# A change to a kernel

A Trainium2 kernel in raw Bass. Each change is traced through the code before it is run; then its result is given, and at the end why.

## The inputs

From the reference program:

~~~python
D_MODEL = 1024
BATCH = 1
SEQ = 512
DEPTH = 2
GRID_W = 64
CTX_LEN = 256
Q_BLOCK = 128
ROPE_BASE = 10000.0
EPS = 1e-6
NEG_INF = -1e30
MLA_HEADS = 8
MLA_Q_RANK = 256
MLA_KV_RANK = 128
MLA_NOPE = 64
MLA_ROPE = 32
MLA_V = 64
SWA_HEADS = 8
SWA_KV_HEADS = 2
SWA_DIM = 64
SWA_WINDOW = 128
NA_HEADS = 8
NA_DIM = 64
NA_KH = 8
NA_KW = 16
GQA_HEADS = 4
GQA_KV_HEADS = 2
GQA_DIM = 128
D_FF = 2816
CONV_W = 3
EVEN_MLA_IN = MLA_Q_RANK + MLA_KV_RANK + MLA_ROPE
EVEN_SWA_IN = (SWA_HEADS + 2 * SWA_KV_HEADS) * SWA_DIM
EVEN_IN = EVEN_MLA_IN + EVEN_SWA_IN
EVEN_MIX = MLA_HEADS * MLA_V + SWA_HEADS * SWA_DIM
ODD_NA_IN = 3 * NA_HEADS * NA_DIM
ODD_GQA_IN = (GQA_HEADS + 2 * GQA_KV_HEADS) * GQA_DIM
ODD_IN = ODD_NA_IN + ODD_GQA_IN
ODD_MIX = NA_HEADS * NA_DIM + GQA_HEADS * GQA_DIM
kernel_name = 'hybrid_mla_swa_natten_gqa_convffn_prefix'
~~~

The reference program's inputs, by name, type and shape:

~~~text
x: float32 [1, 512, 1024]
c: float32 [1, 1024]
ctx: float32 [1, 256, 1024]
c_ctx: float32 [1024]
ada_w: float32 [2, 1024, 6144]
ada_b: float32 [2, 6144]
pre_mix_g: float32 [2, 1024]
post_mix_g: float32 [2, 1024]
pre_ffn_g: float32 [2, 1024]
post_ffn_g: float32 [2, 1024]
ffn_up: float32 [2, 1024, 5632]
ffn_conv_w: float32 [2, 3, 2816]
ffn_conv_b: float32 [2, 2816]
ffn_down: float32 [2, 2816, 1024]
even_w_in: float32 [1, 1024, 1184]
even_w_out: float32 [1, 1024, 1024]
mla_q_norm_g: float32 [1, 256]
mla_w_uq: float32 [1, 256, 768]
mla_kv_norm_g: float32 [1, 128]
mla_w_ukv: float32 [1, 128, 1024]
swa_sink: float32 [1, 8]
odd_w_in: float32 [1, 1024, 2560]
odd_w_out: float32 [1, 1024, 1024]
na_rpb: float32 [1, 8, 15, 31]
gqa_q_g: float32 [1, 128]
gqa_k_g: float32 [1, 128]
~~~

## The kernel

This version passes the check below. Parts that the changes do not touch are left out, as marked.

~~~python
import math
from collections import namedtuple
from contextlib import ExitStack
import concourse.bass as bass
import numpy as np
from concourse import mybir
P = 128
D = 1024
LAT, CTX = 512, 256
ROWS = LAT + CTX
LT, NT = LAT // P, ROWS // P
KC = D // P
GRID_W = 64
EPS = 1e-6
NEG = -1e30
Q_RANK, KV_RANK, ROPE_D, NOPE = 256, 128, 32, 64
MLA_IN = Q_RANK + KV_RANK + ROPE_D
MLA_D = NOPE + ROPE_D
# ... lines 19 to 43 left out
def run_loop(eng, first, last, body, chain=None, growth=0):
# ... lines 45 to 57 left out
class Attention:
    def __init__(self, name, heads, d, dv, tiles, mix_chunk, pairs, behind=None):
# ... lines 60 to 63 left out
        self.acols = ROWS if self.full else LAT
        self.units = [self.unit(t) for t in ([0, 4, 1, 5, 2, 3] if self.full else range(LT))]
# ... lines 66 to 72 stand in the diff
        self.first = int(name == "mla")
        follows = {"mla": 2, "na": 3}.get(name, 0)
# ... lines 75 to 82 left out
        for k, (p, u) in enumerate(self.steps):
# ... lines 84 to 88 left out
                r += 1
            elif p + 1 == pairs and u in self.prep_at[:follows]:
# ... lines 91 to 98 stand in the diff
        if self.name == "na":
            return t, (WIN_AT[t] // 8, 2), (WIN_TILES, NT - LT)
# ... lines 101 to 107 left out
    def first_step(self, p):
        return p * self.nu
# ... lines 110 to 119 left out
    _, (a, n), (b, m) = unit
# ... lines 121 to 123 left out
def build(nc, I, C, out):
    fp32, f32r = mybir.dt.float32, mybir.dt.float32r
    ALU, ACT, AX = mybir.AluOpType, mybir.ActivationFunctionType, mybir.AxisListType
    ds = bass.ds
# ... lines 128 to 135 stand in the diff
    ctx = ExitStack()
    with ctx:
# ... lines 138 to 146 left out
        w_raw = sb("w_raw", [P, 2, 2048])
        w_hi, w_lo = sb("w_hi", [P, 2, 2048], f32r), sb("w_lo", [P, 2, 2048], f32r)
        ident = sb("ident", [P, P])
        rope = {w: sb(f"rope{w}", [P, LT, 2, w]) for w in (16, 32, 64)}
# ... lines 151 to 188 left out
        at = [arena_at]
# ... lines 190 to 196 left out
        lat_t = [split(f"latent_{x}", [P, 3, ROWS]) for x in ("hi", "lo")]
        at[0] = at_end
# ... lines 199 to 205 left out
        qt = [plain(ROWS) for _ in range(2)]
        kt = [plain(ROWS) for _ in range(2)]
        xt = [plain(ROWS) for _ in range(2)]
        pe_kt = plain(ROWS)
# ... lines 210 to 214 left out
        q_raw = [plain(NT * P) for _ in range(2)]
        k_raw = [plain(NT * P) for _ in range(2)]
# ... lines 217 to 219 left out
        tmp = [plain(512) for _ in range(2)]
        bias_at = cur[0]
# ... lines 222 to 227 stand in the diff
        cur[0] = G_EL + Y_EL - 2 * NT * P
        x_raw = [plain(NT * P) for _ in range(2)]
# ... lines 230 to 237 left out
        ps = ctx.enter_context(nc.psum_tensor("ps", [P, 8 * 512], fp32))
        def bank(b, n=512, off=0):
            return ps[:, b * 512 + off:b * 512 + off + n]
# ... lines 241 to 245 left out
        w_hi_done, w_lo_done = sem("w_hi_done"), sem("w_lo_done")
        ada_in = [sem("ada_in0"), sem("ada_in1")]
        ada_out = [sem("ada_out0"), sem("ada_out1")]
        mm_done, piece_hi = sem("mm_done"), sem("piece_hi")
        acc_evac = sem("acc_evac")
# ... lines 251 to 263 left out
        kpe_out = sem("kpe_out")
        head_in = [sem("head_in0"), sem("head_in1")]
        v_in = [sem("v_in0"), sem("v_in1")]
# ... lines 267 to 270 left out
        s_done, mx_done, exp_done, rc_done, p_scaled = (sem("s_done"), sem("mx_done"), sem("exp_done"),
# ... lines 272 to 279 left out
        MLA = Attention("mla", 8, MLA_D, 64, NT, 0, 4)
        SWA = Attention("swa", 8, 64, 64, NT, 4, 4, MLA)
        NA = Attention("na", 8, 64, 64, LT, 0, 4)
        GQA = Attention("gqa", 4, 128, 128, LT, 4, 2, NA)
        ATT = [[MLA, SWA], [NA, GQA]]
        head_fills, v_fills = {"mla": 0}, {"mla": 0}
        for prev, a in ((MLA, SWA), (SWA, NA), (NA, GQA)):
            head_fills[a.name] = head_fills[prev.name] + prev.pairs // 2 * prev.load_inc
            v_fills[a.name] = v_fills[prev.name] + prev.pairs // 2 * prev.v_inc
        IN_CHUNKS = [[(0, MLA_IN, range(NT)), (MLA_IN, 512, range(NT)), (MLA_IN + 512, 256, range(NT))],
# ... lines 290 to 295 stand in the diff
        CONSTS = [(band[:, :], C["band"]), (colmask[:, :, :], C["colmask"])]
        CONSTS += [(rope[w][:, :, :, :], C[f"rope{w}"]) for w in rope]
# ... lines 298 to 309 left out
        N0, N1 = ROWT
        accs = [sum(len(c[2]) for c in IN_CHUNKS[l]) for l in range(2)]
# ... lines 312 to 319 stand in the diff
            ("up0", dict(t=ADA_UNITS, mm=2 * FT, w=FT, f=FT)),
            ("down0", dict(mm=FT * N0, w=FT, ev=2 * N0, g=FT)),
# ... lines 322 to 335 left out
        def heads_of(c, nh, d, a=0, b=None):
            return lambda v: v[:, c:c + nh * d].rearrange("p (h d) -> p h d", d=d)[:, :, a:b]
        plain_chunk = dict(n=512, norms=[], gains=[], rope=None)
        IN_SPECS = [
            [dict(n=MLA_IN, norms=[(0, Q_RANK), (Q_RANK, KV_RANK)], gains=[g_mla[:, 0:Q_RANK], g_mla[:, Q_RANK:]],
# ... lines 341 to 374 stand in the diff
                return base("in0", "t") + ADA_IN0[g - ADA_FIRST]
            return base("up0", "t") + g
# ... lines 377 to 379 left out
        def stages_stored(eng, n):
            for s in range(STAGES):
                eng.wait_ge(stage_out[s], 16 * ((n + STAGES - 1 - s) // STAGES))
# ... lines 383 to 435 left out
        def _(sp):
            def raw_free(u):
                at_least(sp, w_lo_done, u - 1)
            def k_unit(u, w, k0, kn, c0, cn):
                raw_free(u)
                v = w.rearrange("(k p) c -> p k c", p=P)
                dst = w_raw[:, u % 2, 0:kn * cn].rearrange("p (k c) -> p k c", c=cn)
                if kn == 1:
                    for a, b in ((0, cn // 2), (cn // 2, cn)):
                        sp.dma_start(dst[:, 0, a:b], v[:, k0, c0 + a:c0 + b]).then_inc(w_in[u % 2], 16)
                else:
                    for a, b in ((0, kn // 2), (kn // 2, kn)):
                        sp.dma_start(dst[:, a:b, :], v[:, k0 + a:k0 + b, c0:c0 + cn]).then_inc(w_in[u % 2], 16)
# ... lines 449 to 453 left out
            def down_unit(layer, k, half, slot, at=0):
                for j in range(2):
                    src = I["ffn_down"][layer][ds((k + j) * P, P), half * 512:(half + 1) * 512]
                    sp.dma_start(w_raw[:, slot, at + j * 512:at + (j + 1) * 512], src)\
                        .then_inc((w_in_late if at else w_in)[slot], 16)
# ... lines 459 to 504 left out
            def base_loads(p):
                at_least(sp, bias_ready, 2 * p)
                for rq in range(8):
                    row = 2 * p * 15 + 7 - rq
# ... lines 509 to 525 stand in the diff
                        for r in range(8):
                            src = bass.AP(values.tensor, values.offset + r * GRID_W * ODD_IN,
                                          [[ODD_IN, HALO], [8 * ODD_IN, WIN_TILES], [1, P]])
                            sp.dma_start(v_win[s][r * HALO:(r + 1) * HALO], src).then_inc(v_in[s], 16)
                        dst = v[:, LT:NT]
                        src = proj[1][LAT:ROWS, p * P + 1024:p * P + 1024 + P].rearrange("(t p) c -> p t c", p=P)
                    else:
                        sp.dma_start(gqa_x[s].rearrange("p (t c) -> p t c", t=LT),
                                     rows(proj[1], (2 * p + 1) * P + 1536, P, LT)).then_inc(v_in[s], 16)
                        dst, src = v, rows(proj[1], p * P + 2048 + 256, P)
                    sp.dma_start(dst, src).then_inc(v_in[s], 16)
                def load(p, s):
                    def put(dst, src):
                        sp.dma_start(dst, src).then_inc(head_in[s], 16)
                    q = q_raw[s].rearrange("p (t c) -> p t c", t=NT)
                    k = k_raw[s].rearrange("p (t c) -> p t c", t=NT)
# ... lines 542 to 562 stand in the diff
                            put(k[:, :, x * 64:(x + 1) * 64], rows(proj[0], p // 2 * 64 + MLA_IN + 512, 64))
                    elif a.name == "na":
# ... lines 565 to 569 left out
                for p in range(a.pairs):
                    s = p % 2
                    if p >= 2:
                        pn, pa, pp = name, a, p - 2
                    elif before is not None:
                        pn, pa = before
                        pp = pa.pairs - 2 + p
# ... lines 577 to 583 stand in the diff
                    load(p, s)
                    sp.wait_ge(pv_done, PV0 + base(pn, "pv") + pa.first_step(pp + 1))
# ... lines 586 to 603 left out
            units = [(I["even_w_in"][0], 4 * n, 4, c, cn) for c, cn, _ in IN_CHUNKS[0] for n in range(2)]
# ... lines 605 to 608 left out
                early_unit(i)
            for n in (2, 3):
# ... lines 611 to 617 stand in the diff
                if n == 6:
                    sp.wait_ge(kpe_out, 16 * NT)
# ... lines 620 to 623 left out
            for layer in range(2):
                names = [("mla", "swa"), ("na", "gqa")][layer]
# ... lines 626 to 632 stand in the diff
                    stages_stored(sp, base("na", "st"))
                head_loads(names[1], ATT[layer][1], (names[0], ATT[layer][0]))
# ... lines 635 to 651 left out
                def up_trip(i):
                    for k in range(2):
                        wait_apart(sp, (w_lo_done, i * 2 + (w_up + 2 + k - 1)))
# ... lines 655 to 661 left out
                for half in range(2):
                    w0 = w_down + half * (FT // 2)
                    def down_trip(i):
                        for k in range(2):
                            wait_apart(sp, (w_lo_done, i * 2 + (w0 + k - 1)))
                            down_unit(layer, i * 4 + 2 * k, half, (w0 + k) % 2)
                    if half:
                        sp.wait_ge(w_lo_done, w0 - 1)
# ... lines 670 to 684 left out
                    if half:
                        sp.wait_ge(w_lo_done, w_down + split_place(17) + 1)
# ... lines 687 to 694 left out
                if layer == 0:
                    w_in1 = base("in1", "w")
                    units = [(I["odd_w_in"][0], 4 * n, 4, c, cn) for c, cn, _ in IN_CHUNKS[1] for n in range(2)]
# ... lines 698 to 711 left out
        def _(pe):
# ... lines 713 to 719 left out
            def ada_mm(i):
                r = ada_round(0, ADA_FIRST + i)
                ring_free(r)
                pe.wait_ge(early_in[i % 3], 32 * (i // 3 + 1))
                for k in range(KC):
                    c = k % GROUPS * GROUP
                    last = mm(bank(6 + r % 2, ADA_COLS)[c:c + GROUP, :], silu[:, k, :], early_raw[i % 3][:, k, :],
                              start=k < GROUPS, stop=k >= KC - GROUPS)
                last.then_inc(t_done, 1)
# ... lines 729 to 760 left out
            def weights(u):
                pe.wait_ge(w_lo_done, u + 1)
# ... lines 763 to 780 left out
                def part(n, t):
                    weights(u + n)
                    turned("norm2", t)
                    unit_mm((u + n) % 2, [t], 4, 512, (act_hi, act_lo), 4 * n, n == 0, n == 1)
# ... lines 785 to 793 left out
            def bank_free(b):
                at_least(pe, acc_evac, last_use[b])
            def unit_mm(slot, tiles, kn, n, lhs, k0, start, stop, wk0=0, after=None, before=None):
                wh = w_hi[:, slot, :]
                wl = w_lo[:, slot, :]
                for b, t in enumerate(tiles):
# ... lines 800 to 805 left out
                    for k in range(kn):
                        rows = slice(t * P, (t + 1) * P)
# ... lines 808 to 813 left out
            def turned_mm(slot, full, n):
                for b in range(4):
# ... lines 816 to 829 left out
                    last.then_inc(mm_done, 1)
            def first_tile(layer, b):
                name = f"in{layer}"
                u = base(name, "w")
                _, cn, tiles = IN_CHUNKS[layer][0]
# ... lines 835 to 838 left out
            def in_projection(layer):
                name = f"in{layer}"
                u, ev = base(name, "w"), base(name, "ev")
                u0 = u
                pe.wait_ge(t_free, base(name, "t"))
                t0 = base(name, "t")
                for ci, (c0, cn, tiles) in enumerate(IN_CHUNKS[layer]):
# ... lines 846 to 863 left out
                    for b in range(len(tiles)):
                        last_use[b] = ev + b + 1
                    if layer and ci == TURNED[layer]:
                        last_use[4:8] = last_use[0:4]
# ... lines 868 to 891 stand in the diff
                def turns(r, left, right):
# ... lines 893 to 903 left out
                def prep(p, i):
                    what, (left, right) = a.preps[i]
                    if a.name == "gqa" and what == "x":
                        pe.wait_ge(v_in[p % 2], v_fills[name] + (p // 2 + 1) * a.v_inc)
# ... lines 908 to 912 left out
                def prep_in(p):
                    pe.wait_ge(head_in[p % 2], head_fills[name] + (p // 2 + 1) * a.load_inc)
                def scores(k):
                    p, u = a.steps[k]
                    s = p % 2
                    t, before, behind = a.units[u]
                    rows = slice(t * P, (t + 1) * P)
                    parts = []
                    for side, (key, n) in enumerate((before, behind)):
                        if n:
                            off = 512 - n * P if side == 0 else 512
                            parts.append((off, n * P, slice(key * P, (key + n) * P)))
                    def out_of(x, off, n):
                        return ps[:, 2 * x * 512 + off:2 * x * 512 + off + n]
                    if a.name == "na":
# ... lines 928 to 931 left out
                        for x in range(2):
                            h = slice(64 * x, 64 * x + 64)
                            mm(out_of(x, 512, CTX), na_q[p][h, rows], na_k[p][h, LAT:ROWS], start=True, stop=True)\
                                .then_inc(s_done, 1)
                        return
                    if a.name == "gqa":
                        for x in range(2):
                            for off, n, keys in parts:
                                last = mm(out_of(x, off, n), (qt, xt)[x][s][:, rows], kt[s][:, keys],
                                          start=True, stop=True)
# ... lines 942 to 958 stand in the diff
                    return both.rearrange("p r (b c) -> p b r c", b=2)
                def on_grid(rows, c0, n):
                    return rows.rearrange("p (r c) -> p r c", c=GRID_W)[:, :, c0:c0 + n]
# ... lines 962 to 968 left out
                def pv(k):
                    p, u = a.steps[k]
                    s, t = p % 2, a.units[u][0]
                    keys = keys_of(a.units[u])
# ... lines 973 to 975 left out
                    if u == 0:
                        pe.wait_ge(v_in[s], v_fills[name] + (p // 2 + 1) * a.v_inc)
# ... lines 978 to 1224 left out
        def _(act):
# ... lines 1226 to 1234 left out
            def split_hi(u, s, n, per=None):
                A(w_hi[:, s, 0:n], w_raw[:, s, 0:n], ACT.Copy).then_inc(w_hi_done, 1)
# ... lines 1237 to 1313 left out
            def first_half(t):
                A(Y[:, t, 0:512], bank(t), ACT.Copy)
                A(bank(t), bank(t), ACT.Square, accum_out=ssy[:, 0, t:t + 1]).then_inc(acc_evac, 1)
            def in_projection(layer, sizes):
                W0 = base(f"in{layer}", "w")
                def split(n):
                    c = n // 2 if n // 2 < len(IN_CHUNKS[layer]) else n - 1
                    tiles = in_tiles(layer, c)
# ... lines 1322 to 1333 stand in the diff
                        act.wait_ge(mm_done, in_done(layer, c, x))
                        p = nsq % 2
                        if spec["norms"] and nsq >= 2:
                            act.wait_ge(head_rs, nsq - 1)
                        for k, (at, w) in enumerate(spec["norms"]):
                            off = p * sum(w for _, w in spec["norms"]) + at
# ... lines 1340 to 1343 left out
                            dst = mla_in[t]
                        else:
# ... lines 1346 to 1351 stand in the diff
                        if c == TURNED[layer]:
                            A(na_k[p][:, LAT:ROWS], bank(4 + p, CTX), ACT.Copy)
                            A(na_k[p][:, 0:LAT], bank(p), ACT.Copy).then_inc(acc_evac, 1)
# ... lines 1355 to 1358 left out
                        A(by_column, bank(p).rearrange("p (r t c) -> p r t c", t=LT, c=HALO), ACT.Copy)\
                            .then_inc(acc_evac, 1)
                def latents():
                    for b in range(NT):
                        r = base("in0", "t") + TURN0 + b
                        act.wait_ge(t_done, r + 1)
                        A(lat_t[0][:, :, b * P:(b + 1) * P],
                          bank(6 + r % 2, 3 * P).rearrange("p (k r) -> p k r", k=3), ACT.Copy).then_inc(t_hi, 1)
# ... lines 1367 to 1376 left out
                    for c in range(3, 7):
                        evict(c)
# ... lines 1379 to 1385 stand in the diff
                R0, S0, V0 = base(name, "tt"), base(name, "s"), base(name, "pv")
                last_step = len(a.steps) - 1
                def left(r, dst, n):
                    act.wait_ge(left_done, R0 + r + 1)
# ... lines 1390 to 1396 stand in the diff
                    A(dst, bank(7, n * P), ACT.Copy).then_inc(right_free, 1)
                def exp(k, x):
                    n, s = len(keys_of(a.units[a.steps[k][1]])), k % 2
# ... lines 1400 to 1409 left out
                def outputs(p):
                    act.wait_ge(pv_done, PV0 + V0 + a.first_step(p + 1))
                    c = a.mix_chunk + p
                    if a.name == "gqa":
                        A(act_hi[:, c + p:c + p + 2, 0:LAT], ps[:, 4 * 512:6 * 512].rearrange("p (k r) -> p k r", k=2),
                          ACT.Copy).then_inc(o_hi, 1)
                    else:
                        b = 4 + p % 2 if a.name == "na" else 4
                        A(act_hi[:, c, 0:a.acols], ps[:, b * 512:b * 512 + a.acols], ACT.Copy).then_inc(o_hi, 1)
                def begin():
                    if a.first:
                        left(0, pe_kt[:, 0:3 * P], 3)
# ... lines 1422 to 1428 stand in the diff
                run = run_of(first, second)
# ... lines 1430 to 1449 left out
            def out_projection(layer):
                name = f"out{layer}"
                T, mm0, u0 = ROWT[layer], base(name, "mm"), base(name, "w")
                for n in range(2):
                    if n:
                        for t in range(T):
                            act.wait_ge(mm_done, mm0 + T + t + 1)
                            first_half(t)
                    act.wait_ge(mm_done, mm0 + (n + 1) * T)
                    w_loaded(u0 + n + 2)
                    split_hi(None, n % 2, 2048)
            def next_split(norm_name, name, n):
                act.wait_ge(mm_done, base(name, "mm") if n else first_slot_free(norm_name))
                w_loaded(base(name, "w") + n)
                split_hi(None, n, 2048)
            def feed_up(layer):
# ... lines 1466 to 1469 left out
                def tile(i, k, size, free):
                    wait_apart(act, (mm_done, i * 4 + (M0 + 2 * k + (2 if layer == 0 else 1))),
# ... lines 1472 to 1477 left out
                    A(c, c, ACT.Gelu_apprx_tanh).then_inc(gelu, 1)
                    act.wait_ge(mm_done, i * 4 + (M0 + 2 * k + 2))
# ... lines 1480 to 1490 left out
            def feed_down(layer):
                name = f"down{layer}"
                T, cols = ROWT[layer], (ROWS if layer == 0 else LAT)
                M0, U0, G0, W0 = base(name, "mm"), base(name, "w"), base(name, "g"), base(name, "w")
# ... lines 1495 to 1547 left out
        def _(dve):
# ... lines 1549 to 1710 left out
            def finish(layer, c, x, t):
                spec = IN_SPECS[layer][c]
                ev, st, done, nsq = in_counts(layer, c, x)
                dst = mla_in[t] if layer == 0 and c == 0 else stage[st % STAGES][:, 0:spec["n"]]
                dve.wait_ge(acc_evac, ev + 1)
                rotary = spec["rope"] is not None and t < LT
                if spec["norms"]:
                    dve.wait_ge(head_rs, nsq + 1)
# ... lines 1719 to 1744 left out
                V.tensor_add(x_[:, :, 1, :], a[:, :, 1, :], b[:, :, 0, :]).then_inc(staged, 1)
            def in_projection(layer):
# ... lines 1747 to 1752 stand in the diff
                        for i in ADA_AT.get((u, b), []):
                            early_evac(i)
# ... lines 1755 to 1759 left out
                for c in range(len(IN_CHUNKS[layer])):
                    if layer == 0 and c:
                        if c == 2:
                            for b in range(NT):
                                dve.wait_ge(t_hi, base("in0", "th") + b + 1)
                                r = base("in0", "t") + TURN0 + b
                                rows = slice(b * P, (b + 1) * P)
# ... lines 1767 to 1769 left out
                            ada(2 * c, b)
                    split(2 * c)
# ... lines 1772 to 1778 stand in the diff
                if piece < 3:
                    dve.wait_ge(piece_hi, 3 * n + piece + 1)
                    V.tensor_sub(w_lo[:, u % 2, cols], w_raw[:, u % 2, cols], w_hi[:, u % 2, cols].bitcast(fp32))
                else:
                    dve.wait_ge(w_hi_done, u + 1)
                    minus_hi(w_lo[:, u % 2, cols], w_raw[:, u % 2, cols], w_hi[:, u % 2, cols], w_lo_done)
            def attention(name, a):
                R0, S0, V0, H0 = base(name, "tt"), base(name, "s"), base(name, "pv"), base(name, "hd")
                last_step = len(a.steps) - 1
                def right(r, dst, n):
                    dve.wait_ge(right_done, R0 + r + 1)
# ... lines 1790 to 1796 stand in the diff
                    t, (key, n), (_, m) = a.units[u]
                    s, c = k % 2, ROWS - (n + m) * P
# ... lines 1799 to 1805 left out
                    dve.wait_ge(s_done, S0 + 2 * k + x + 1)
# ... lines 1807 to 1824 left out
                def reciprocal(k, x):
                    dve.wait_ge(exp_done, S0 + 2 * k + x + 1)
                    V.reciprocal(rinv[:, k % 2, x:x + 1], rsum[:, k % 2, x:x + 1]).then_inc(rc_done, 1)
# ... lines 1828 to 2013 left out
        def _(pool):
# ... lines 2015 to 2068 left out
            def in_projection(layer):
# ... lines 2070 to 2073 left out
                def rs(c, x):
                    _, _, _, nsq = in_counts(layer, c, x)
                    pool.wait_ge(squares, nsq + 1)
                    at = 0
                    groups = [(Q_RANK, 1), (KV_RANK, 1)] if layer == 0 else [(P, len(IN_SPECS[layer][c]["norms"]))]
                    for k, (w, cnt) in enumerate(groups):
                        root(rsh[:, nsq % 2, at:at + cnt], ssh[:, nsq % 2, at:at + cnt], w,
                             head_rs if k == len(groups) - 1 else None)
# ... lines 2082 to 2087 stand in the diff
                        pool.wait_ge(acc_evac, ev + 1)
                    n = IN_SPECS[layer][c]["n"]
                    if layer == 0 and c == 0:
                        pool.dma_start(proj[0][t * P:(t + 1) * P, Q_RANK + KV_RANK:MLA_IN],
# ... lines 2092 to 2098 stand in the diff
                        .then_inc(stage_out[st % STAGES], 16)
                def chunk(c, u, first=0):
# ... lines 2101 to 2112 left out
                for c in range(TURNED[layer]):
# ... lines 2114 to 2117 left out
                    if layer and c == 0:
                        hide_edges()
# ... lines 2120 to 2126 stand in the diff
                strip = na_base[:, 15 * x:15 * x + 8]
                for m, to, n, at in ((0, 0, HALO, HALF), (0, HALO, HALF, HALO + HALF), (1, 0, HALO, 0),
# ... lines 2129 to 2179 left out
def shape_constants():
# ... lines 2181 to 2184 left out
    for w in (16, 32, 64):
        d = 2 * w
        freqs = f32(10000.0) ** (-np.arange(d // 4, dtype=f32) * f32(4.0) / f32(d))
        rows, cols = (pos // GRID_W).astype(f32), (pos % GRID_W).astype(f32)
# ... lines 2189 to 2207 left out
    arrays, I, C = {}, {}, {}
# ... lines 2209 to 2222 left out
~~~

## The check

Each version is built for the chip and then run in the instruction-level simulator with its race detector on. The run must end, and the outputs must be finite and agree with the reference within bounds. A version can fail by a data race, a semaphore race, a deadlock, NaN or inf, wrong values, a read of memory that it has not written, or a refusal by the build. The simulator fills memory that was never written with NaN and refuses most reads of bytes that still belong to an earlier tile.

## Change 1, to the kernel above

~~~diff
--- before.py
+++ after.py
@@ -66,7 +66,7 @@
         self.nu = len(self.units)
         self.steps = [(p, u) for p in range(pairs) for u in range(self.nu)]
         halves, lat = ((0, 1, 2), (3, 4, 5)), ((0, 1), (2, 3))
-        self.preps = {"mla": [("q", halves), ("k", halves), ("x", halves)], "swa": [("q", halves), ("k", halves)],
+        self.preps = {"mla": [("x", halves)], "swa": [("q", halves), ("k", halves)],
                       "na": [], "gqa": [("q", lat), ("k", halves), ("x", lat)]}[name]
         self.prep_at = [1, 2, 3] if self.full else [0, 1, 2]
         n = len(self.preps)
@@ -91,8 +91,8 @@
                 self.next_round[self.prep_at.index(u)] = r
                 r += 1
         self.rounds = r
-        self.load_inc = 16 * {"mla": 8, "swa": 3, "na": 0, "gqa": 2}[name]
-        self.v_inc = 16 * {"mla": 2, "swa": 1, "na": 8 + 1, "gqa": 2}[name]
+        self.load_inc = 16 * {"mla": 4, "swa": 3, "na": 0, "gqa": 2}[name]
+        self.v_inc = 16 * {"mla": 1, "swa": 1, "na": 8 + 1, "gqa": 2}[name]
     def unit(self, t):
         if self.name in ("mla", "gqa"):
             return (t, (0, 3), (3, 3)) if t < LT else (t, (4, 1), (5, 1))
@@ -128,8 +128,8 @@
     def scratch(name, shape):
         return nc.dram_tensor(name, shape, fp32)
     proj = [scratch("proj_even", [ROWS, EVEN_IN]), scratch("proj_odd", [ROWS, ODD_IN])]
-    mla_q = scratch("mla_q", [ROWS, 8 * MLA_D])
-    mla_kv = scratch("mla_kv", [ROWS, 8 * 2 * NOPE])
+    mla_pe = scratch("mla_pe", [ROWS, 8 * ROPE_D])
+    mla_v = scratch("mla_v", [ROWS, 8 * NOPE])
     xs = [scratch(f"x_after_{n}", [ROWS, D]) for n in ("mix0", "ffn0", "mix1")]
     mods = scratch("mods", [2, 2, 6 * D])
     toeplitz = scratch("toeplitz", [8 * 15, GRID_W * TZ_W])
@@ -222,6 +222,9 @@
         na_bias = [[plain(3 * 8 * WIN).rearrange("p (m n) -> p m n", m=3) for _ in range(2)] for _ in range(2)]
         v_win = [plain(WIN_TILES * P).rearrange("p (t c) -> p t c", c=P) for _ in range(2)]
         gqa_x = [arena[:, cur[0] - (2 - n) * WIN_TILES * P:][:, 0:LT * P] for n in range(2)]
+        mla_k = [q_raw[0], k_raw[0], q_raw[1], k_raw[1]]
+        mla_q = [qt[0], xt[0], kt[1], qt[1]]
+        mla_x = [kt[0], xt[1]]
         na_k = [qt[0], kt[0], xt[0], kt[1]]
         na_q = [qt[1][:, 0:LAT], xt[1][:, 0:LAT], *tmp]
         na_base = pe_kt[:, 0:23 * WIN].rearrange("p (r j) -> p r j", j=WIN)
@@ -290,6 +293,9 @@
                      [(1536, 512, range(LT)), (1024, 512, range(NT)), (2048, 512, range(NT)),
                       (512, 512, range(4)), (0, 512, range(4))]]
         TURNED = (len(IN_CHUNKS[0]), 3)
+        MLA_PE, MLA_QT, MLA_V, MLA_KT = range(3, 7)
+        TURNED0 = (MLA_QT, MLA_KT)
+        MLA_PARTS = ((MLA_PE, 6, 0), (MLA_QT, 6, NT), (MLA_V, 7, 0), (MLA_KT, 7, NT))
         ROWT = [NT, LT]
         CVEC = [(cvec[:, :, :], C["streams"])]
         FIRST = [(ident[:, :], C["ident"]), (sel[:, :, :], C["sel"])]
@@ -312,8 +318,8 @@
         PHASES = [
             ("ada", dict(t=WIDES)),
             ("norm0", dict(norm_growth(NT, 0, 1, 2), mod=0)),
-            ("in0", dict(t=22, th=NT, mm=2 * accs[0] + 4 * NT, w=8, ev=accs[0] + 4 * NT,
-                         st=accs[0] - NT + 4 * NT, nsq=NT)),
+            ("in0", dict(t=22, th=NT, mm=2 * accs[0] + 2 * NT + 8, w=8, ev=accs[0] + 2 * NT + 8,
+                         st=accs[0] - NT + 2 * NT, nsq=NT)),
             ("mla", att_growth(MLA)), ("swa", att_growth(SWA)),
             ("out0", dict(mm=4 * N0, w=4, ev=2 * N0)),
             ("norm1", norm_growth(N0, 1, 1, 2)),
@@ -341,34 +347,46 @@
                   rope=(heads_of(Q_RANK + KV_RANK, 1, ROPE_D), 16)),
              dict(n=512, norms=[], gains=[], rope=(heads_of(0, 8, 64), 32)),
              dict(n=256, norms=[], gains=[], rope=(heads_of(0, 2, 64), 32))] +
-            [dict(n=384, norms=[], gains=[], rope=(heads_of(0, 4, MLA_D, NOPE, MLA_D), 16)), plain_chunk] * 2,
+            [dict(n=256, norms=[], gains=[], rope=(heads_of(0, 8, ROPE_D), 16))] + [plain_chunk] * 3,
             [dict(n=512, norms=[(k * P, P) for k in range(4)], gains=[g_gqa[:, 0, :]] * 4, rope=(heads_of(0, 4, P), 64)),
              plain_chunk,
              dict(n=512, norms=[(k * P, P) for k in range(2)], gains=[g_gqa[:, 1, :]] * 2, rope=(heads_of(0, 2, P), 64)),
              plain_chunk, plain_chunk]]
         def in_tiles(layer, c):
-            return list(IN_CHUNKS[layer][c][2]) if c < len(IN_CHUNKS[layer]) else list(range(NT))
+            if c < len(IN_CHUNKS[layer]):
+                return list(IN_CHUNKS[layer][c][2])
+            return list(range(4 if c in TURNED0 else NT))
         def on_vector(layer, c, t):
             spec = IN_SPECS[layer][c]
             return bool(spec["norms"]) or (spec["rope"] is not None and t < LT)
         def in_counts(layer, c, x):
             before = [(b, t) for b in range(c + 1) for n, t in enumerate(in_tiles(layer, b)) if b < c or n < x]
-            latent = sum(layer == 0 and b == 0 for b, _ in before)
+            latent = sum(layer == 0 and (b == 0 or b in TURNED0) for b, _ in before)
             name = f"in{layer}"
             return (base(name, "ev") + len(before), base(name, "st") + len(before) - latent,
                     base_staged[layer] + sum(on_vector(layer, b, t) for b, t in before),
                     base(name, "nsq") + sum(bool(IN_SPECS[layer][b]["norms"]) for b, _ in before))
         def in_done(layer, c, x):
-            n = sum(2 * len(in_tiles(layer, b)) if b < len(IN_CHUNKS[layer]) else NT for b in range(c))
+            n = sum((2 if b < len(IN_CHUNKS[layer]) else 1) * len(in_tiles(layer, b)) for b in range(c))
             return base(f"in{layer}", "mm") + n + (len(in_tiles(layer, c)) if c < len(IN_CHUNKS[layer]) else 0) + x + 1
         base_staged = [0, sum(on_vector(0, c, t) for c in range(7) for t in in_tiles(0, c))]
         ADA_AT = {(1, 5): [0, 1], (2, 1): [2], (2, 3): [3], (2, 5): [4], (3, 1): [5], (3, 3): [6], (3, 5): [7],
-                  (4, 5): [8], (5, 2): [9], (5, 5): [10], (6, 2): [11], (6, 5): [12], (7, 5): [13], (6, 8): [14],
-                  (6, 11): [15]}
+                  (4, 5): [8], (5, 2): [9], (5, 5): [10], (6, 2): [11], (6, 6): [12], (6, 8): [13], (7, 0): [14],
+                  (7, 6): [15]}
         TURN0 = 8
         def base(name, what):
             return BASE[name][what]
         PV0 = OL0 = 1
+        def split_views(n):
+            raw = w_raw[:, n % 2, :]
+            if n == 4:
+                raw = raw[:, 0:16 * MLA_D].rearrange("p (k h c) -> p k h c", k=2, h=8)
+                def part(at, width):
+                    return lambda w: w[:, n % 2, 0:16 * MLA_D].rearrange("p (k c) -> p k c", k=2)[:, :, at:at + 8 * width]\
+                        .rearrange("p k (h c) -> p k h c", h=8)
+                return [(part(0, NOPE), raw[:, :, :, 0:NOPE]), (part(8 * NOPE, ROPE_D), raw[:, :, :, NOPE:MLA_D])]
+            return [(lambda w: w[:, n % 2, 0:16 * NOPE].rearrange("p (s h c) -> p h s c", s=2, h=8),
+                     raw[:, 0:16 * NOPE].rearrange("p (h s c) -> p h s c", h=8, s=2))]
         ADA_IN0 = list(range(TURN0)) + list(range(TURN0 + NT, 22))
         def ada_round(layer, g):
             if layer == 0:
@@ -509,17 +527,16 @@
                     src = bass.AP(toeplitz, row * GRID_W * TZ_W + GRID_W - 1 - HALO // 2,
                                   [[TZ_W - 1, HALO], [GRID_W * TZ_W, 23], [1, WIN]])
                     sp.dma_start(na_base[rq * HALO:(rq + 1) * HALO], src).then_inc(base_in, 16)
-            def head_loads(name, a, before):
+            def head_loads(name, a, before, weights=()):
                 def rows(src, c, n, tiles=NT):
                     return src[0:tiles * P, c:c + n].rearrange("(t p) c -> p t c", p=P)
                 def load_v(p, s):
                     v = v_raw[s].rearrange("p (t c) -> p t c", t=NT)
                     if a.name == "mla":
-                        for x in range(2):
-                            sp.dma_start(v[:, :, x * 64:(x + 1) * 64],
-                                         rows(mla_kv, (2 * p + x) * 2 * NOPE + NOPE, NOPE)).then_inc(v_in[s], 16)
-                        return
-                    if a.name == "swa":
+                        if p == 0:
+                            stages_stored(sp, base("mla", "st"))
+                        dst, src = v, rows(mla_v, p * P, P)
+                    elif a.name == "swa":
                         dst, src = v[:, :, 0:64], rows(proj[0], p // 2 * 64 + MLA_IN + 640, 64)
                     elif a.name == "na":
                         values = proj[1][0:LAT, p * P + 1024:p * P + 1024 + P]
@@ -542,21 +559,12 @@
                     if a.name == "mla":
                         pe_q = x_first if p == 0 else x_raw[s].rearrange("p (t c) -> p t c", t=NT)
                         if p == 0:
-                            stages_stored(sp, base("mla", "st") - 3 * NT)
+                            stages_stored(sp, base("mla", "st") - NT)
                         elif p == 1:
                             sp.wait_ge(t_free, base("mla", "t"))
-                        else:
-                            stages_stored(sp, base("mla", "st"))
                         for x in range(2):
-                            h = 2 * p + x
-                            put(q[:, :, x * NOPE:(x + 1) * NOPE], rows(mla_q, h * MLA_D, NOPE))
                             for g in (2 * x, 2 * x + 1):
-                                put(pe_q[:, :, g * ROPE_D:(g + 1) * ROPE_D], rows(mla_q, h * MLA_D + NOPE, ROPE_D))
-                        if p == 0:
-                            stages_stored(sp, base("mla", "st") - 2 * NT)
-                        for x in range(2):
-                            h = 2 * p + x
-                            put(k[:, :, x * NOPE:(x + 1) * NOPE], rows(mla_kv, h * 2 * NOPE, NOPE))
+                                put(pe_q[:, :, g * ROPE_D:(g + 1) * ROPE_D], rows(mla_pe, (2 * p + x) * ROPE_D, ROPE_D))
                     elif a.name == "swa":
                         put(q, rows(proj[0], p * P + MLA_IN, P))
                         for x in range(2):
@@ -577,7 +585,12 @@
                     else:
                         load(p, s)
                         load_v(p, s)
+                        if p:
+                            for n in weights:
+                                k_unit(n, *units[n])
                         continue
+                    if a.name == "swa" and pn == "mla":
+                        sp.wait_ge(s_done, base("mla", "s") + 2 * MLA.first_step(2 * p + 2))
                     if pa.preps:
                         sp.wait_ge(left_free, base(pn, "tt") + pa.prep_end(pp))
                         sp.wait_ge(right_free, base(pn, "tt") + pa.prep_end(pp))
@@ -611,7 +624,7 @@
                 k_unit(n, *units[n])
             sp.wait_ge(h_ready, base("norm0", "h") + NT)
             early_unit(2)
-            for n, late in ((4, (3, 4)), (5, (5, 6, 7)), (6, (8, 9)), (7, (10, 11)), (8, (12, 13)), (9, (14, 15))):
+            for n, late in ((4, (3, 4)), (5, (5, 6, 7)), (6, (8, 9)), (7, (10, 11, 12, 13, 14, 15))):
                 k_unit(n, *units[n])
                 for i in late:
                     early_unit(i)
@@ -626,7 +639,7 @@
                 nm, nf = ("norm1", "norm2") if layer == 0 else ("norm3", "norm4")
                 if layer:
                     stages_stored(sp, base("in1", "st") + LT + NT)
-                head_loads(names[0], ATT[layer][0], None)
+                head_loads(names[0], ATT[layer][0], None, [] if layer else range(8, 10))
                 for n in (-2, -1):
                     k_unit(base(f"out{layer}", "w") + 4 + n, *units[n])
                 if layer == 1:
@@ -868,24 +881,40 @@
                     ev += len(tiles)
                 if layer == 0:
                     pe.wait_ge(t_free, t0 + TURN0 + NT)
-                    for half in range(2):
-                        for kn, k0, n, u in ((2, 0, 384, u0 + 6), (1, 2, 512, u0 + 7)):
-                            if half == 0:
-                                weights(u)
-                            wh = w_hi[:, u % 2, 0:kn * 2 * n].rearrange("p (k c) -> p k c", k=kn)
-                            wl = w_lo[:, u % 2, 0:kn * 2 * n].rearrange("p (k c) -> p k c", k=kn)
-                            for b in range(NT):
-                                bank_free(b)
-                                last_use[b] = ev + b + 1
+                    for c, u, at in MLA_PARTS:
+                        kn, k0, nope, width = ((2, 0, 0, 8 * MLA_D), (1, 2, 0, 16 * NOPE))[u - 6]
+                        if at == 0:
+                            weights(u0 + u)
+                        wh, wl = w_hi[:, u % 2, :], w_lo[:, u % 2, :]
+                        for b, _ in enumerate(in_tiles(0, c)):
+                            bank_free(b)
+                            last_use[b] = ev + b + 1
+                            if c in TURNED0:
+                                if b % 2 == 0:
+                                    bank_free(4 + b // 2)
+                                for cols_to, rows in ((bank(b), slice(0, LAT)),
+                                                      (bank(4 + b // 2, CTX, CTX * (b % 2)), slice(LAT, ROWS))):
+                                    for k in range(kn):
+                                        cols = slice(k * width + b * P, k * width + (b + 1) * P)
+                                        last = three_turned(cols_to, wh[:, cols], wl[:, cols], lat_t[0][:, k0 + k, rows],
+                                                            lat_t[1][:, k0 + k, rows], k == 0, k == kn - 1)
+                            else:
+                                n = IN_SPECS[0][c]["n"]
                                 for k in range(kn):
                                     rows = slice(b * P, (b + 1) * P)
-                                    cols = slice(half * n, (half + 1) * n)
+                                    cols = slice(k * width + 8 * NOPE, k * width + 8 * NOPE + n)
                                     last = three(bank(b, n), lat_t[0][:, k0 + k, rows], lat_t[1][:, k0 + k, rows],
-                                                 wh[:, k, cols], wl[:, k, cols], k == 0, k == kn - 1)
-                                last.then_inc(mm_done, 1)
-                                for i in ADA_AT.get((u, half * NT + b), []):
-                                    ada_mm(i)
-                            ev += NT
+                                                 wh[:, cols], wl[:, cols], k == 0, k == kn - 1)
+                            last.then_inc(mm_done, 1)
+                            for i in ADA_AT.get((u, at + b), []):
+                                ada_mm(i)
+                        if c in TURNED0:
+                            last_use[4], last_use[5] = ev + 2, ev + 4
+                        ev += len(in_tiles(0, c))
+            def three_turned(o, s_hi, s_lo, m_hi, m_lo, start, stop):
+                mm(o, s_hi, m_hi, start=start, stop=False)
+                mm(o, s_hi, m_lo, start=False, stop=False)
+                return mm(o, s_lo, m_hi, start=False, stop=stop)
             def attention(name, a):
                 R0, S0, V0, H0 = base(name, "tt"), base(name, "s"), base(name, "pv"), base(name, "hd")
                 d, dv, last_step = a.d, a.dv, len(a.steps) - 1
@@ -942,17 +971,18 @@
                             last.then_inc(s_done, 1)
                         return
                     rope = a.name == "mla"
+                    queries, turned_keys = (mla_q[p], mla_k[p]) if rope else (qt[s], kt[s])
                     for m, (off, n, keys) in enumerate(parts):
                         for x in range(2):
                             h = slice(64 * x, 64 * x + 64)
-                            last = mm(out_of(x, off, n), qt[s][h, rows], kt[s][h, keys], start=True, stop=not rope)
+                            last = mm(out_of(x, off, n), queries[h, rows], turned_keys[h, keys], start=True, stop=not rope)
                             if not rope and m == len(parts) - 1:
                                 last.then_inc(s_done, 1)
                     if rope:
                         for x in range(2):
                             for m, (off, n, keys) in enumerate(parts):
                                 g = slice((2 * x + m) * ROPE_D, (2 * x + m + 1) * ROPE_D)
-                                last = mm(out_of(x, off, n), xt[s][g, rows], pe_kt[g, keys], start=False, stop=True)
+                                last = mm(out_of(x, off, n), mla_x[s][g, rows], pe_kt[g, keys], start=False, stop=True)
                             last.then_inc(s_done, 1)
                 def key_grid(rows, c0):
                     both = rows.rearrange("p (r c) -> p r c", c=GRID_W)[:, :, c0:c0 + WIN]
@@ -1322,12 +1352,20 @@
                     other = 0 if c >= 3 and layer == 0 or n % 2 else len(tiles)
                     act.wait_ge(mm_done, in_done(layer, c, len(tiles) - 1) - other)
                     w_loaded(W0 + n + 2)
-                    split_hi(None, (W0 + n) % 2, sizes[n])
+                    if layer == 0 and n in (4, 5):
+                        for to, raw in split_views(n):
+                            last = A(to(w_hi), raw, ACT.Copy)
+                        last.then_inc(w_hi_done, 1)
+                    else:
+                        split_hi(None, (W0 + n) % 2, sizes[n])
                 def evict(c):
                     spec = IN_SPECS[layer][c]
                     n = spec["n"]
                     if layer and c >= TURNED[layer]:
                         turned(c)
+                        return
+                    if layer == 0 and c in TURNED0:
+                        turned_latents(c)
                         return
                     for x, t in enumerate(in_tiles(layer, c)):
                         ev, st, _, nsq = in_counts(layer, c, x)
@@ -1346,6 +1384,17 @@
                             at_least(act, stage_out[st % STAGES], 16 * (st // STAGES))
                             dst = stage[st % STAGES][:, 0:n]
                         A(dst, bank(x, n), ACT.Copy).then_inc(acc_evac, 1)
+                def turned_latents(c):
+                    if c == MLA_QT:
+                        act.wait_ge(mm_done, in_done(0, c, 3))
+                    else:
+                        act.wait_ge(kpe_out, 16 * NT)
+                    for p in range(4):
+                        act.wait_ge(mm_done, in_done(0, c, p))
+                        homes = mla_q if c == MLA_QT else mla_k
+                        for x in range(2 * (p % 2)):
+                            A(homes[p - 1 + x][:, LAT:ROWS], bank(4 + p // 2, CTX, CTX * x), ACT.Copy)
+                        A(homes[p][:, 0:LAT], bank(p), ACT.Copy).then_inc(acc_evac, 1)
                 def turned(c):
                     for p in range(4):
                         act.wait_ge(mm_done, in_done(layer, c, p))
@@ -1379,7 +1428,7 @@
             def out_piece(n, piece):
                 u, cols = base("out0", "w") + n, slice(512 * piece, 512 * piece + 512)
                 if piece == 0:
-                    act.wait_ge(mm_done, in_done(0, 6, NT - 1))
+                    act.wait_ge(mm_done, in_done(0, MLA_KT, 3))
                     w_loaded(u)
                 A(w_hi[:, u % 2, cols], w_raw[:, u % 2, cols], ACT.Copy)                    .then_inc(w_hi_done if piece == 3 else piece_hi, 1)
             def attention(name, a):
@@ -1390,7 +1439,7 @@
                     A(dst, bank(6, n * P), ACT.Copy).then_inc(left_free, 1)
                 def prep(p, i):
                     what, (tiles, _) = a.preps[i]
-                    dst = {"q": qt, "k": kt, "x": xt}[what][p % 2]
+                    dst = {"q": qt, "k": kt, "x": mla_x if a.name == "mla" else xt}[what][p % 2]
                     left(a.prep_round[p, i], dst[:, tiles[0] * P:(tiles[-1] + 1) * P], len(tiles))
                 def first_right(r, dst, n):
                     act.wait_ge(right_done, R0 + r + 1)
@@ -1422,7 +1471,7 @@
                         first_right(0, pe_kt[:, 3 * P:], 3)
                     for i, (what, (_, tiles)) in enumerate(a.preps):
                         prep(0, i)
-                        dst = {"q": qt, "k": kt, "x": xt}[what][0]
+                        dst = {"q": qt, "k": kt, "x": mla_x if a.name == "mla" else xt}[what][0]
                         first_right(a.prep_round[0, i], dst[:, tiles[0] * P:(tiles[-1] + 1) * P], len(tiles))
                 return ActStage(a, begin, exp, probs, outputs, prep)
             def attention_stages(first, second):
@@ -1747,6 +1796,12 @@
                 W0 = base(f"in{layer}", "w")
                 sizes = ([2048] * 2 + [1024] * 2 + [2 * 8 * MLA_D, 16 * NOPE] + [2048] * 2, [2048] * 10)[layer]
                 def split(n):
+                    if layer == 0 and n in (4, 5):
+                        dve.wait_ge(w_hi_done, W0 + n + 3)
+                        for to, raw in split_views(n):
+                            last = V.tensor_sub(to(w_lo), raw, to(w_hi).bitcast(fp32))
+                        last.then_inc(w_lo_done, 1)
+                        return
                     split_lo(W0 + n + 2, n % 2, sizes[n])
                 def ada(u, b):
                     if layer == 0:
@@ -1772,7 +1827,7 @@
                     chunk(c, 2 * c + 1)
                     split(2 * c + 1)
                 if layer == 0:
-                    for c, u, first in ((3, 6, 0), (4, 7, 0), (5, 6, NT), (6, 7, NT)):
+                    for c, u, first in MLA_PARTS:
                         chunk(c, u, first)
             def out_piece(n, piece):
                 u, cols = base("out0", "w") + n, slice(512 * piece, 512 * piece + 512)
@@ -1790,7 +1845,7 @@
                     V.tensor_copy(dst, bank(7, n * P)).then_inc(right_free, 1)
                 def prep(p, i):
                     what, (_, tiles) = a.preps[i]
-                    dst = {"q": qt, "k": kt, "x": xt}[what][p % 2]
+                    dst = {"q": qt, "k": kt, "x": mla_x if a.name == "mla" else xt}[what][p % 2]
                     right(a.prep_round[p, i], dst[:, tiles[0] * P:(tiles[-1] + 1) * P], len(tiles))
                 def minima(k, x):
                     p, u = a.steps[k]
@@ -2082,6 +2137,8 @@
                         at += cnt
                 def store(c, x, t):
                     ev, st, done, _ = in_counts(layer, c, x)
+                    if layer == 0 and c in TURNED0:
+                        return
                     if on_vector(layer, c, t):
                         pool.wait_ge(staged, done + 1)
                     else:
@@ -2092,7 +2149,7 @@
                                        mla_in[t][:, Q_RANK + KV_RANK:MLA_IN]).then_inc(kpe_out, 16)
                         return
                     if layer == 0 and c >= 3:
-                        dst, at = ((mla_q, mla_kv)[(c - 3) % 2], (c - 3) // 2 * n)
+                        dst, at = (mla_pe if c == MLA_PE else mla_v), 0
                     else:
                         dst, at = proj[layer], IN_CHUNKS[layer][c][0]
                     pool.dma_start(dst[t * P:(t + 1) * P, at:at + n], stage[st % STAGES][:, 0:n])\
@@ -2120,7 +2177,7 @@
                         for x in range(2):
                             mask(0, x)
                 if layer == 0:
-                    for c, u, first in ((3, 6, 0), (4, 7, 0), (5, 6, NT), (6, 7, NT)):
+                    for c, u, first in MLA_PARTS:
                         chunk(c, u, first)
             def mask(p, x):
                 pool.wait_ge(base_in, (p + 1) * 8 * 16)
~~~

### Trace

1. The hunks in order.
 - MLA preps shrink to `x`; `load_inc` becomes 64 and `v_inc` 16.
 - Scratch becomes `mla_pe` [768,256] and `mla_v` [768,512].
 - Aliases `mla_k`, `mla_q`, `mla_x` are added over raw and turned buffers.
 - Chunk constants and `MLA_PARTS` appear; in0 growth, specs, `in_tiles`, `in_counts`, `in_done`, `ADA_AT` and `split_views` change.
 - SP: `mla_v`/`mla_pe` loads, moved units 8 and 9, an added `s_done` wait, early units 10 to 15 after unit 7.
 - PE: MLA_PARTS loop into banks 0-5, `three_turned`, scores operands.
 - ACT and DVE: split views, `turned_latents`, `mla_x` destinations, `out_piece` wait.
 - Pool: `store` skips TURNED0 and uses new destinations.

2. Weight layout. Unit 6 raw is [k=2][h=8][96]. `part(0, NOPE)` puts nope at k*768+h*64, and `part(8*NOPE, ROPE_D)` puts rope at k*768+512+h*32. PE reads QT at `k * width + b * P` (width 768, b=3 gives 384..511) and PE at k*768+512, n=256. Unit 7 has raw order (h,s,c) and goes to (s,h,c): keys at 0..511, values at 512..1023; KT reads b*128 and V reads 512, n=512. Both agree. Each view has at most three free dims. Each pair of copies increments only on the last, once per unit. The Trainium skill (ScalarE and VectorE queues are strict FIFO) gives the queue order; DVE waits `w_hi_done` at W0+n+3, which is unit n+2 plus one. For n=4 this is unit 6, slot 0. Consistent.

3. Counts. Tiles for c=3..6 are 6, 4, 6, 4, so 20 increments; the phase says 2*6+8 = 20 for both mm and ev. `st` adds 12: PE and V only, since `in_counts` subtracts TURNED0 and chunk 0. `in_done(0,6,3)` adds 6+4+6+0+3+1 = 20, the end. Pool returns early on TURNED0, while `on_vector` is false there (no norms, rope None), so `staged` is not expected.

4. PSUM. Could the context halves spoil each other? For b=0 PE writes bank 0 [512] and bank 4 columns 0-255; for b=1 bank 1 and bank 4 columns 256-511; b=2 and b=3 use bank 5. Each has K groups closed before the next `start`. The Trainium skill says `first_mm` clears bits, not data, so half 0 stays. ACT reads bank 4 only at p=1, after `in_done(0,c,1)`, when PE has moved on to bank 2 and 5; bank 5 is read at p=3. Reuse: `last_use[4]=ev+2`, `last_use[5]=ev+4`, and ACT increments after the context copies. Before b=0 `bank_free(4)` covers the previous chunk, before b=2 `bank_free(5)`. No collision.

5. Homes. For p=1, x=0,1 gives homes[0] and homes[1] from offsets 0 and 256. For p=3 it gives homes[2] and [3]. Every home gets columns 0:512 at its own p and 512:768 as context, so all 768 are written. No read of an unwritten half follows.

6. Are the homes free when written? The old load of `q_raw[1]` and `k_raw[1]` waited on `t_free` at the end of in0, probably for early weights. ACT writes them at KT p=2 and 3. The last `ada_mm(15)` sits at (7,6), after KT b=0 on PE, so mm_done for b=1 is later in PE order and covers it. QT waits for all four tiles, covering ada 12 at (6,6) and 13 at (6,8). `q_raw[0]` waits `kpe_out` 96, as SP did. The arena offsets of `qt`, `kt`, `xt` against `x_first`, the raw rope keys, `early_raw` and `lat_t` are in omitted lines, so this part cannot be settled.

7. Is a home overwritten during MLA? `mla_q` = qt0, xt0, kt1, qt1; `mla_x` = kt0, xt1, disjoint. MLA preps touch only kt0 and xt1. SWA prep 0 in the last MLA pair writes qt0 and kt0; pair 3 reads qt1, xt1 and k_raw1. The kt0 readers (pairs 0 and 2) precede that transpose on PE, and ACT/DVE wait for the transpose. SWA prep 1 writes qt1 and kt1 after MLA's scores.

8. SWA raw loads. p=0 waits s_done for first_step(2)=12, 24 increments, so pairs 0 and 1, the readers of q_raw0 and k_raw0, are done. p=1 waits 48, all pairs. SWA pair 1 is not prepared until SWA pair 0, so no cycle arises.

9. Do PE scores wait for the homes? The first prep copies by ACT come after `turned_latents` on the same queue, and their `left_free` increment gates scores as before; later pairs follow it.

10. DMA counts. Each MLA load issues 2*2 puts = 64, and V one = 16. `stages_stored(base("mla","st") - NT)` covers PE, the full value covers V. `head_fills["swa"]` becomes 2*64, `v_fills` 2*16, matching the issued totals.

11. Deadlock through the moved weights? Units 8 and 9 load after p=1, which waits `t_free`. That needs PE through ada 15, which needs units up to 7 and early unit 15, whose buffer is freed by ada 12. All of these are issued before. `raw_free(8)` and `raw_free(9)` need w_lo_done 7 and 8, units 6 and 7. ADA_AT lists 0 to 15 once each, at keys within 0..9 for units 6 and 7. `out_piece` waits for 8 only later. The added early units after unit 7 do not hold back the work that feeds them.

12. Scores operands. `queries[h, rows]` and `turned_keys[h, keys]` both start at partition 0 or 64 and are plain fp32, 768 wide; `mla_x[s][g]` meets `pe_kt[g]`. Legal.

13. No printed line gives a fault. The riskiest access is ACT's write of `mla_q` and `mla_k` in the arena during in_projection; `in_done(0, c, 3)`, `kpe_out` and the (7,6) placement guard it as far as can be read, and the hidden offsets remain the doubt. A race there would be the likeliest failure, but the forecast is a pass.

Verdict before the run: it passes the check (chance of passing: 77 in 100).

### Result

The version passed the check. It also gave the right result on a Trainium2 chip.

## Why change 1 passed

A near version failed with a data race:

~~~text
PsumBankConflict: PSUM bank conflict (core 0): Activation READ(ps) and the earlier PE WRITE(ps) both use PSUM bank 4, partitions 0-31, and nothing orders them: the earlier instruction is PE instruction #781 and engine Activation is only synchronized with PE instructions through #767.
Prior Instruction I-1857 :  PE Matmult out=[dt.float32@ps_set+2304:[[4096, 128], [1, 256]]] in=[dt.float32r@latent_hi_51_set+2048:[[2304, 128], [1, 256]], dt.float32r@w_lo_set+2176:[[4096, 128], [1, 128]]] start_tensor_calc=False stop_tensor_calc=True tile_size=(128, 128) tile_position=(0, 0)  update:S[mm_done]++1
[cut]
~~~

From that version to this one:

~~~diff
--- before.py
+++ after.py
@@ -1392,7 +1392,8 @@
                     for p in range(4):
                         act.wait_ge(mm_done, in_done(0, c, p))
-                        dst = (mla_q if c == MLA_QT else mla_k)[p]
-                        A(dst[:, LAT:ROWS], bank(4 + p // 2, CTX, CTX * (p % 2)), ACT.Copy)
-                        A(dst[:, 0:LAT], bank(p), ACT.Copy).then_inc(acc_evac, 1)
+                        homes = mla_q if c == MLA_QT else mla_k
+                        for x in range(2 * (p % 2)):
+                            A(homes[p - 1 + x][:, LAT:ROWS], bank(4 + p // 2, CTX, CTX * x), ACT.Copy)
+                        A(homes[p][:, 0:LAT], bank(p), ACT.Copy).then_inc(acc_evac, 1)
                 def turned(c):
                     for p in range(4):
~~~

The easiest place to break is PSUM banks 4 and 5, where two turned tiles share one bank. PE puts the context halves of b=0 and b=1 at `bank(4 + b // 2, CTX, CTX * (b % 2))`, so bank 4 stays under PE writes until b=1 finishes. `for x in range(2 * (p % 2))` makes ACT read it only at p=1, after `in_done(0, c, 1)`. Bank 5 is likewise read only at p=3. `last_use[4], last_use[5] = ev + 2, ev + 4` holds PE back until those copies have incremented `acc_evac`.

The near version read `bank(4 + p // 2, ...)` at p=0. The named write fits MLA_KT, b=1: `ps_set+2304` is 4*512+256, `w_lo_set+2176` is slot 1 plus 128, and `latent_hi` offset 2048 is 2*768+512. ACT had waited only for b=0, so its likely read is columns 0-255 of bank 4 while PE writes 256-511. MLA_QT escapes this in the near version, because `act.wait_ge(mm_done, in_done(0, c, 3))` comes first.

The deciding rule is the Trainium skill's PSUM page: two engines may not access one bank and quadrant at once, even at disjoint columns. The message agrees, naming partitions 0-31.

The trace in hindsight. The forecast was right. Step 4 decided it: ACT reads bank 4 only at p=1, while b=2 writes banks 2 and 5, and the `ev+2` and `ev+4` thresholds guard reuse. Step 5 correctly accounts for all 768 columns of every home. Step 6 rested on left-out arena offsets and guessed "probably for early weights"; step 9 rested on the left-out scores waits, and step 7 partly on left-out preparation waits. The pass settles these doubts for the simulator, and the chip run gave right results too. It does not show which unseen line orders each access.

To carry over. When two matmul outputs are packed into one PSUM bank and quadrant and evacuated by another engine, check that the first read waits for the last write there, not just for its own columns (or that the later write waits for that read), and that reuse of the bank and quadrant waits for the last read.
